# A change to a kernel

A Trainium2 kernel in raw Bass. Each change is traced through the code before it is run; then its result is given, and at the end why.

## The inputs

From the reference program:

~~~python
D_MODEL = 2048
BATCH = 1
SEQ = 256
DEPTH = 1
GRID_W = 64
CTX_LEN = 256
EPS = 1e-6
A_WIDTH = D_MODEL // 2
A_HEAD = 64
A_HEADS = A_WIDTH // A_HEAD
A_DECAY_RANK = 64
A_ICLR_RANK = 64
A_LN_EPS = 64e-5
B_WIDTH = D_MODEL // 2
B_HEADS = 4
B_KEY = B_WIDTH // 2
B_DK = B_KEY // B_HEADS
B_DV = B_WIDTH // B_HEADS
B_GATE_RANK = 16
B_GATE_NORM = 16.0
B_CHUNK = 64
IN_SIZES = (3 * A_WIDTH, A_WIDTH, 2 * A_DECAY_RANK, 2 * A_ICLR_RANK,
            B_KEY, B_KEY, B_WIDTH, B_WIDTH, 2 * B_GATE_RANK, D_MODEL, D_MODEL)
P_IN = 3 * A_WIDTH + A_WIDTH + 2 * A_DECAY_RANK + 2 * A_ICLR_RANK + 2 * B_KEY + 2 * B_WIDTH + 2 * B_GATE_RANK + 2 * D_MODEL
_first_inputs = first_inputs
_narrow_inputs = first_inputs
DEPTH_2 = 2
HEAD_DIM = 128
ROPE_THETA = 10000.0
NORM_EPS = 1e-6
A_HEADS_2 = 8
A_WIDTH_2 = A_HEADS_2 * HEAD_DIM
DIL_CONFIGS = ((128, 1), (512, 4), (2048, 16))
B_VDIM = 2 * HEAD_DIM
B_WIDTH_2 = B_HEADS * B_VDIM
Q_BLOCK = 128
C_HEADS = D_MODEL // HEAD_DIM
def setup_inputs(seed=0):
    out = dict(first_inputs(seed))
    for name, value in second_inputs(seed + 1).items():
        if name != "x":
            out[name + "_2"] = value
    return out
def setup_inputs(seed=0):
    import zlib
    import numpy as np
    out = dict(_drawn_inputs(seed))
    spreads = {}
    factors = {'norm_ab_2': 4.393, 'subln_ab_2': 8.0, 'norm_c_2': 8.0, 'final_norm_2': 2.84}
    for name, (base, spread) in spreads.items():
        noise = np.random.default_rng([zlib.crc32(name.encode()), seed]).standard_normal(out[name].shape)
        drawn = base * np.exp(spread * noise) if base else spread * noise
        out[name] = __import__('jax').numpy.asarray(drawn.astype(out[name].dtype))
    for name, factor in factors.items():
        out[name] = (out[name] * factor).astype(out[name].dtype)
    return out
~~~

## The kernel

This version passes the check below. Parts that the changes do not touch are left out, as marked.

~~~python
import itertools
import math
from contextlib import ExitStack
import concourse.bass as bass
from concourse import mybir
F32 = mybir.dt.float32
F32R = mybir.dt.float32r
ALU = mybir.AluOpType
ACT = mybir.ActivationFunctionType
AX = mybir.AxisListType
P = 128
T = 256
# ... lines 13 to 17 left out
C = 64
# ... lines 19 to 38 left out
NARROW = 32
# ... lines 40 to 61 left out
def build(nc, stream, narrow, xT, par, pair_par, gk_w, consts, consts2, outT):
    ctx = ExitStack()
    with ctx:
        def sb(name, cols, dt=F32, parts=P):
            return ctx.enter_context(nc.sbuf_tensor(name, [parts, cols], dt))
# ... lines 67 to 81 left out
        ps = ctx.enter_context(nc.psum_tensor("ps", [P, 8, 512], F32))
# ... lines 83 to 86 left out
            def wait(self, eng, value):
                eng.wait_ge(self.sem, value + self.base)
# ... lines 89 to 125 left out
        def split_hi(act, slot, s):
# ... lines 127 to 135 left out
            nc.scalar.activation(high, raw[slot], ACT.Copy).then_inc(hi_done, 1)
# ... lines 137 to 155 left out
        def parts_copy(act, held, bank):
            return nc.scalar.activation(held, ps[:, bank, T:], ACT.Copy)
        def parts_sum(dve, held, bank):
            return nc.vector.tensor_tensor(ps[:, bank, 0:T], ps[:, bank, 0:T], held, ALU.add)
        def mm_wide(pe, slot, s, bank, hl, k0, first, last, tile_ready=None):
# ... lines 161 to 173 left out
        both = slice(0, 2)
# ... lines 175 to 187 left out
        for s, at in EARLY_AT.items():
# ... lines 189 to 192 left out
        row = W[:, 8192:8448].rearrange("p (q n) -> p q n", q=2)
# ... lines 194 to 334 left out
        def act_row(act, q):
# ... lines 336 to 338 left out
            nc.scalar.activation(row[:, q % 2, :], ps[:, 1 - q % 2, 0:P], ACT.Copy).then_inc(s_row, 1)
# ... lines 340 to 367 left out
        def act_narrow(act, n):
            act.wait_ge(nraw_in[n], 16)
            nc.scalar.activation(nhi[:, n, 0:NW], nraw[n], ACT.Copy).then_inc(nhi_done, 1)
        def act_mod(act):
# ... lines 372 to 378 left out
            nc.scalar.activation(part, ps[:, 7, :], ACT.Copy).then_inc(s_part, 1)
# ... lines 380 to 423 left out
        def pe_lora(pe, kt):
# ... lines 425 to 430 left out
            cols = slice(NARROW * k, NARROW * k + P)
            nc.tensor.matmul(ps[:, 4, :], nhi[:, half, cols], ahi[:, :, kt, :], **ends[0])
            nc.tensor.matmul(ps[:, 4, :], nhi[:, half, cols], alo[:, :, kt, :], start=False, stop=False)
            ins = nc.tensor.matmul(ps[:, 4, :], nlo[:, half, cols], ahi[:, :, kt, :], **ends[1])
# ... lines 435 to 444 left out
        def act_lora(act):
# ... lines 446 to 452 left out
            nc.scalar.activation(LWA[:, 1, :], ps[:, 3, :], ACT.Copy).then_inc(s_lcp, 1)
        def pool_narrow(pool, n):
            pool.wait_ge(nhi_done, n + 1)
            nc.gpsimd.tensor_tensor(nlo[:, n, 0:NW], nraw[n], nhi[:, n, 0:NW].bitcast(F32), ALU.subtract).then_inc(nlo_done, 1)
        def pool_lora(pool):
            nc.gpsimd.memset(narrow_pads.bitcast(F32), 0.0).then_inc(s_pads, 1)
            for n in range(2):
                split_lo(pool, 2 * n, 2 * n)
                split_lo(pool, 2 * n + 1, 2 * n + 1)
                pool_narrow(pool, n)
        place = [0]
        def area(cols):
            a = place[0]
            place[0] += cols
            assert place[0] <= WORK, place[0]
            return W[:, a:a + cols]
        YA = area(KT // 2 * T).rearrange("p (k t) -> p k t", t=T)
        dd = "p (d t) -> p d t"
        turns = [area(1024).rearrange(dd, d=2) for _ in range(2)]
        halves = [area(512) for _ in range(2)]
        KA = area(1024).rearrange(dd, d=2)
        assert place[0] == KEYS_AT
        BE = area(1024).rearrange(dd, d=2)
        MB = area(1024).rearrange(dd, d=2)
        YY = area(1024).rearrange(dd, d=2)
        XT = area(1024).rearrange(dd, d=2)
        TA, CW = MB, YY
        YY5 = YY[:, 0, 0:T].rearrange("p (b t) -> p b t", b=2)
        MK = area(1024).rearrange(dd, d=2)
        BKR = area(1024)
        BKR5 = BKR.rearrange("p (h d b c t) -> p h b d c t", h=2, b=2, d=2, c=2)
        tok1 = area(1024)
        tok2 = area(1024)
        BT = tok1.rearrange("p (d c f) -> p d c f", d=2, c=4)
        KTK = tok2.rearrange("p (d c f) -> p d c f", d=2, c=4)
        VT = area(512).rearrange("p (c f) -> p c f", c=4)
        assert place[0] == SUMS_AT
        RR, UU = area(P), area(P)
        SD = area(P).rearrange(dd, d=2)
        ST = area(256).rearrange("p (b d v) -> p b d v", b=2, d=2)
        decays = [area(16).rearrange("p (q d) -> p q d", d=2) for _ in range(2)]
        kck = area(1024)
        kc, kkn = kck[:, 0:512], kck[:, 512:]
        rc, vc = area(256), area(512)
        zt, zs, bon, bonp = area(256), area(256), area(256), area(256)
        pad0 = area(396)
        padk = pad0.rearrange("p (y x) -> p y x", y=6)
        padr = area(396).rearrange("p (y x) -> p y x", y=6)
        padc = area(258)
        params = [area(NPP) for _ in range(2)]
        hpar = area(8)
        ysum, ydev, ytmp, yrs = (tok2[:, T * n:T * n + T] for n in range(4))
        kst_ = small[:, 64:68]
        one = cns[:, CN["one"]].rearrange("p (d t) -> p d t", d=2)
        merge = cns[:, CN["merge"]].rearrange("p (l d t) -> p l d t", l=4, d=2)
        last = cns[:, CN["last"]].rearrange("p (d t) -> p d t", d=2)
        strict = cns[:, CN["strict"]].rearrange("p (d t) -> p d t", d=2)
        incl = cns[:, CN["incl"]].rearrange("p (d t) -> p d t", d=2)
        eye = cns[:, CN["eye"]]
        keep = cns[:, CN["keep"]]
        ORDER = ((4, 5, 6, 7, 0, 1, 2, 3), (7, 6, 5, 4, 3, 2, 1, 0))
        LEVELS = 5
        names = ("pst_in:16 hp:3 pad_k:2 pad_v:2 pad_r:1 conv_k:12 conv_v:12 conv_r:9 kk:1 kksq:1 "
                 "nrm_mm:1 lnn:1 rsn:1 kkn_ok:1 lora_mm:4 tw_ok:2 ta_ok:2 logw:1 cw:2 exps:2 ar_ok:4 dec_ok:3 "
# ... lines 517 to 523 stand in the diff
        def pair_unit(j, n):
            return S_PAIR + j * U_PAIR + n
        def sp_pairs(sp):
            for i in range(PAIRS):
                if i < 2:
                    sp.dma_start(params[i], pair_par[i]).then_inc(R["pst_in"].sem, 16)
                for n in range(0 if i else 5, U_PAIR):
                    s = pair_unit(i, n)
                    sp.wait_ge(lo_done, s - RING + 1)
                    load_unit(sp, s % RING, U_BASE + s)
        def side(n):
            return slice(C * n, C * n + C)
        def quarter(n, d):
            return slice(C * n + H * d, C * n + H * d + H)
        def cell(h, a, b=0):
            o = (h * 4 + a * 2 + b) * C
            return slice(o, o + C)
        def chunk(c):
            return slice(C * c, C * c + C)
        H = C // 2
        def cell_x(d, h, a, e):
            o = (((h * 2 + a) * 2 + d) * 2 + e) * C
            return slice(o, o + C)
        def spaced(x, n):
            return x.rearrange("p (q g m) -> p q g m", g=16, m=1 << n)
        def halved(x, n, d):
            return x.rearrange("p (q two m) -> p q two m", two=2, m=1 << n)[:, :, d, :]
        def pieces(pe, s, out, sel, k0, per):
            high, low = parts_of(s)
            pe.wait_ge(lo_done, s + 1)
            for k in range(UK):
                mh, ml = ahi[:, sel, k0 + k, :], alo[:, sel, k0 + k, :]
                nc.tensor.matmul(out, high[:, k, :], mh, start=k0 + k == 0, stop=False)
                nc.tensor.matmul(out, high[:, k, :], ml, start=False, stop=False)
                ins = nc.tensor.matmul(out, low[:, k, :], mh, start=False, stop=k0 + k == KT - 1)
                if k == UK - 1:
                    ins.then_inc(unit_used, 1)
                if (k + 1) % per == 0:
                    yield
        def key_bank(j):
            return 1 if j else 5
        def proj(pe, j):
            def tile(n, out, sel, per):
                for u in range(2):
                    yield from pieces(pe, pair_unit(j, n + u), out, sel, UK * u, per)
            if j:
                R["pad_v"].wait(pe, 2 * j)
            else:
                pe.wait_ge(s_root, 1)
            yield from tile(0, ps[:, key_bank(j), :], both, 1)
            if j:
                R["bonp_ok"].wait(pe, j)
            yield from tile(2, ps[:, 0, 0:T], 0, 2)
            if j:
                R["pad_k"].wait(pe, 2 * j + 2)
            yield from tile(4, ps[:, 1, :], both, 1)
            R["lnn"].wait(pe, j + 1)
            yield from tile(6, ps[:, 0, 0:T], 0, 2)
        def gla_first(pe):
            R["pad_v"].wait(pe, 2 * PAIRS)
            for u in range(2):
                yield from pieces(pe, S_GLA + u, ps[:, 1, :], both, UK * u, 1)
            R["bonp_ok"].wait(pe, PAIRS)
            for n in range(2):
                for u in range(2):
                    yield from pieces(pe, S_GLA + 2 + 2 * n + u, ps[:, 0, T * n:T * n + T], 0, UK * u, 2)
            for u in range(2):
                yield from pieces(pe, S_GLA + 6 + u, ps[:, 2, :], both, UK * u, 1)
        def pe_lora_out(pe, j, a):
            for d in range(2):
                nc.tensor.matmul(ps[:, 6 + d, :], params[j % 2][side(d), PP_W2 + P * a:PP_W2 + P * a + P],
                                 LWA[side(d), a, :], start=True, stop=True).then_inc(R["lora_mm"].sem, 1)
        def head_sum(out, high, low):
            nc.tensor.matmul(out, headr, high, start=True, stop=False)
            return nc.tensor.matmul(out, headr, low, start=False, stop=True)
        def pe_knorm(pe, j):
            if not j:
                R["headr"].wait(pe, 1)
            R["ksl"].wait(pe, j + 1)
            R["pad_r"].wait(pe, j + 1)
            head_sum(ps[:, 0, :], key_hi, key_lo).then_inc(R["nrm_mm"].sem, 1)
        def both_ways(q):
            for d in range(2):
                c = ORDER[d][q]
                for h in range(2):
# ... lines 609 to 616 stand in the diff
            def fill(n):
                for _ in range(n):
                    next(feed, None)
            def square(left, right, bank):
                for d in range(2):
                    for c in range(8):
                        for h in range(2):
                            ins = nc.tensor.matmul(ps[side(c % 2), bank + h, cell(d, c // 4, c // 2 % 2)],
                                                   left[side(h), d, chunk(c)], right[side(h), d, chunk(c)],
                                                   start=True, stop=True)
                return ins
            def keys(h):
                for d in range(2):
                    for c in range(8):
                        ins = nc.tensor.matmul(ps[side(c % 2), 7, cell(d, c // 4, c // 2 % 2)],
                                               KA[side(h), d, chunk(c)], AL[side(h), d, chunk(c)], start=True, stop=True)
                ins.then_inc(R["prod_k"].sem, 1)
            def queries(h):
                for kind, vec in enumerate((BE, KA)):
                    for d in range(2):
                        for c in range(4):
                            o = ((d * 2 + kind) * 2 + c // 2) * C
                            ins = nc.tensor.matmul(ps[side(c % 2), 7, o:o + C], vec[side(h), d, chunk(c)],
                                                   RHO[side(h), d, chunk(c)], start=True, stop=True)
                ins.then_inc(R["prod_q"].sem, 1)
            def merged(lv, d):
                for h, a, e, b in cells():
                    o = (h * 2 + a) * H
                    ins = nc.tensor.matmul(ps[side(e), 2 + 2 * d + b, o:o + H], MB[side(b), d, cell(h, a, e)],
                                           halved(X[side(b), cell_x(d, h, a, e)], lv, d), start=True, stop=True)
                ins.then_inc(R["y_mm"].sem, 1)
            def merged_last():
                for h, a, e, b, d in itertools.product(range(2), repeat=5):
                    o, m, x = (h * 2 + a) * H, cell(h, a, e).start + H * (1 - d), cell_x(d, h, a, e).start + H * d
                    p = quarter(b, d)
                    ins = nc.tensor.matmul(ps[quarter(e, 1 - d), 2 + b, o:o + H], MB[p, d, m:m + H], X[p, x:x + H],
                                           start=True, stop=True)
                ins.then_inc(R["y_mm"].sem, 1)
            def grown(lv, d):
                for h, a, b, e in cells():
                    y = ((b * 2 + h) * 2 + a) * H
                    ins = nc.tensor.matmul(spaced(ps[side(b), 2 + 2 * d + e, :], lv)[:, :, h * 2 + a, :],
                                           XT[side(e), d, cell(h, a, b)],
                                           YY[side(e), d, y:y + H].rearrange("p (q m) -> p q m", m=1 << lv),
                                           start=True, stop=True)
                ins.then_inc(R["x_mm"].sem, 1)
            def grown_last():
                for h, a, b, e, d in itertools.product(range(2), repeat=5):
                    o, y = ((h * 2 + a) * 2 + b) * H, (h * 2 + a) * H
                    x = cell(h, a, b).start + H * (1 - d)
                    p = quarter(e, 1 - d)
                    ins = nc.tensor.matmul(ps[quarter(e, d), 4, o:o + H], YY5[p, b, y:y + H], XT[p, d, x:x + H],
                                           start=True, stop=True)
                ins.then_inc(R["xtf_mm"].sem, 1)
            def turn_tiles(lv):
                R["xt_ev"].wait(pe, i * 10 + 2 * lv - 2)
                if lv == 2 and i:
                    R["lnv"].wait(pe, i)
                for d, t, b in itertools.product(range(2), range(4), range(2)):
                    o, x = C * (4 * d + t), P * (t * 2 + d)
                    ins = nc.tensor.transpose(ps[:, (6, 0)[b], o:o + C], X[side(b), x:x + P], ident[side(b), side(b)])
                ins.then_inc(R["t_mm"].sem, 2)
            def turn(lv, d):
                if d:
# ... lines 681 to 690 left out
            def to_tokens(lv):
                if lv == 1:
                    turned(BE[:, 0, :]).then_inc(R["bt_mm"].sem, 1)
                elif lv == 2:
                    R["ev_mk"].wait(pe, i * 2 + 1)
                    turned(BE[:, 1, :]).then_inc(R["bt_mm"].sem, 1)
                elif lv == 3:
                    R["ev_mk"].wait(pe, i * 2 + 2)
                    turned(KA[:, 0, :]).then_inc(R["kt_mm"].sem, 1)
                elif lv == 4:
                    R["ev_q"].wait(pe, i * 2 + 1)
                    turned(KA[:, 1, :]).then_inc(R["kt_mm"].sem, 1)
                else:
                    R["ev_q"].wait(pe, i * 2 + 2)
                    R["conv_v"].wait(pe, i * 12 + 12)
                    turned(vc).then_inc(R["vt_mm"].sem, 1)
            def products(lv):
                if lv == 1:
                    R["bt_ok"].wait(pe, i * 2 + 1)
                    keys(0)
                elif lv == 2:
                    R["bt_ok"].wait(pe, i * 2 + 2)
                    keys(1)
                elif lv == 3:
                    R["kt_ok"].wait(pe, i * 2 + 1)
                    R["rho_ok"].wait(pe, i + 1)
                    queries(0)
                elif lv == 4:
                    R["kt_ok"].wait(pe, i * 2 + 2)
                    queries(1)
            R["be_ok"].wait(pe, i + 1)
            R["ar_ok"].wait(pe, i * 4 + 4)
            square(BE, AL, 2).then_inc(R["prod_b"].sem, 1)
            fill(1)
            square(AL, BE, 4).then_inc(R["prod_a"].sem, 1)
            fill(2)
            pe.addr_align(256, offset=100, max_nops=0)
            R["ka_ok"].wait(pe, i + 1)
            R["zc"].wait(pe, i + 1)
            if i:
                R["ml"].wait(pe, i)
                head_sum(ps[:, 0, 0:T], sum_hi, sum_lo).then_inc(R["mean_mm"].sem, 1)
            fill(2)
            R["ev_mb"].wait(pe, i * 2 + 2)
            for lv in range(1, LEVELS):
                for d in range(2):
                    if lv == 1:
                        R["ev_x"].wait(pe, i * 2 + d + 1)
                    else:
                        R["x_up"].wait(pe, i * 8 + (lv - 2) * 2 + d + 1)
                    merged(lv, d)
                if lv == 1:
                    turn(lv, 0)
                else:
                    turn_tiles(lv)
                fill(1)
                to_tokens(lv)
                if lv == 1:
                    turn(lv, 1)
                    if i:
                        R["dsq"].wait(pe, i)
                        head_sum(ps[:, 0, T:], sum_hi, sum_lo).then_inc(R["var_mm"].sem, 1)
                fill(1)
                R["xt_ev"].wait(pe, i * 10 + lv * 2)
                for d in range(2):
                    R["y_ev"].wait(pe, i * 9 + (lv - 1) * 2 + d + 1)
                    grown(lv, d)
                products(lv)
            fill(1)
            R["x_up"].wait(pe, i * 8 + 8)
            merged_last()
            turn_tiles(LEVELS)
            to_tokens(LEVELS)
            fill(2)
            R["xt_ev"].wait(pe, i * 10 + 10)
            R["bl"].wait(pe, i + 1)
            head_sum(ps[:, 0, 0:T], sum_hi, sum_lo).then_inc(R["bonus_mm"].sem, 1)
            R["y_ev"].wait(pe, i * 9 + 9)
            grown_last()
        def pe_scan(pe, i, feed):
            j = i + 1
            AL, RHO = turns[i % 2], halves[i % 2].rearrange(dd, d=2)
            def fill(n):
                for _ in range(n):
                    next(feed, None)
            def taken_in(q):
                for d, h, tile, b, a, e, cols in both_ways(q):
                    ins = nc.tensor.matmul(ps[side(e), 2 + h, 0:C], MK[side(b), d, cell(h, a, e)], VT[side(b), tile, side(h)],
                                           start=True, stop=q == 0, skip_group_check=True)
                return ins
            fills = FILL if j < PAIRS else FILL_LAST
            R["vt_ok"].wait(pe, i + 1)
            taken_in(0).then_inc(R["rhs_mm"].sem, 1)
            if j < PAIRS:
                R["hp"].wait(pe, j * 3 + 3)
                pe_lora_out(pe, j, 0)
            for q in range(8):
                old = ST[:, q % 2]
                if q:
                    R["taken"].wait(pe, i * 7 + q)
                    R["st_ok"].wait(pe, i * 13 + 2 * q - 1)
                    for d, h, tile, b, a, e, cols in both_ways(q):
                        ins = nc.tensor.matmul(ps[side(e), 2 + h, 0:C], AL[side(h), d, cols], old[side(h), d],
                                               start=False, stop=True, skip_group_check=True)
                    ins.then_inc(R["rhs_mm"].sem, 1)
                fill(fills[q][0])
                if q == 4 and j < PAIRS:
                    R["ta_ok"].wait(pe, j * 2 + 2)
                R["rhs_ev"].wait(pe, i * 8 + q + 1)
# ... lines 800 to 817 stand in the diff
                    pe_lora_out(pe, j, 1)
                R["u_ev"].wait(pe, i * 8 + q + 1)
                if q < 7:
                    for d, h, tile, b, a, e, cols in both_ways(q):
# ... lines 822 to 833 stand in the diff
                        ins.then_inc(R["out_mm"].sem, 1)
                if q == 2 and j < PAIRS:
                    pe_knorm(pe, j)
                fill(fills[q][2])
        def pe_pairs(pe, first):
            for _ in range(2):
                next(first)
            R["hp"].wait(pe, 3)
            pe.wait_ge(s_lcp, 1)
            pe_lora_out(pe, 0, 0)
            for _ in range(4):
                next(first)
            pe.wait_ge(s_lcp, 2)
            R["tw_ok"].wait(pe, 2)
            pe_lora_out(pe, 0, 1)
            for _ in range(14):
                next(first)
            pe_knorm(pe, 0)
            for _ in first:
                pass
            for i in range(PAIRS):
                feed = proj(pe, i + 1) if i + 1 < PAIRS else gla_first(pe)
                pe_inverse(pe, i, feed)
                pe_scan(pe, i, feed)
            return feed
        def image(bank):
            return ps[:, bank, 0:T].rearrange("p (y x) -> p y x", y=4)
        def act_hi(act, j, n):
            s = pair_unit(j, n)
            split_hi(act, s % RING, s)
        def act_tanh_w(act, j):
            if j:
                R["xtf"].wait(act, j * 2)
            for d in range(2):
                R["lora_mm"].wait(act, j * 4 + d + 1)
                nc.scalar.activation(turns[j % 2][:, d, :], ps[:, 6 + d, :], ACT.Tanh, bias=hpar[:, d:d + 1],
                                     scale=0.5).then_inc(R["tw_ok"].sem, 1)
        def act_tanh_a(act, j):
            for d in range(2):
                R["lora_mm"].wait(act, j * 4 + 2 + d + 1)
                nc.scalar.activation(TA[:, d, :], ps[:, 6 + d, :], ACT.Tanh, bias=hpar[:, 2 + d:3 + d],
                                     scale=0.5).then_inc(R["ta_ok"].sem, 1)
        def act_pad_k(act, j):
            act.wait_ge(unit_used, pair_unit(j, 2))
            if j:
                R["conv_v"].wait(act, j * 12)
            nc.scalar.activation(padk[:, 1:5, 1:65], image(key_bank(j)), ACT.Copy).then_inc(R["pad_k"].sem, 1)
            nc.scalar.activation(padc[:, 1:257], ps[:, key_bank(j), T:], ACT.Copy).then_inc(R["pad_k"].sem, 1)
        def act_pad_r(act, j):
            act.wait_ge(unit_used, pair_unit(j, 4))
            if j:
                R["conv_r"].wait(act, j * 9)
            nc.scalar.activation(padr[:, 1:5, 1:65], image(0), ACT.Copy).then_inc(R["pad_r"].sem, 1)
        def act_pad_v(act, j):
            act.wait_ge(unit_used, pair_unit(j, 6))
            R["conv_k"].wait(act, j * 12 + 12)
            nc.scalar.activation(padk[:, 1:5, 1:65], image(1), ACT.Copy).then_inc(R["pad_v"].sem, 1)
            nc.scalar.activation(padc[:, 1:257], ps[:, 1, T:], ACT.Copy).then_inc(R["pad_v"].sem, 1)
        def act_exp_neg(act, j):
            R["cw"].wait(act, j * 2 + 2)
            if j:
                R["kt_mm"].wait(act, 2 * j)
            nc.scalar.activation(KA, CW, ACT.Exp, scale=-1.0).then_inc(R["exps"].sem, 1)
        def act_exp(act, j):
            R["exps"].wait(act, j * 2 + 1)
            nc.scalar.activation(CW, CW, ACT.Exp).then_inc(R["exps"].sem, 1)
        def act_ksq(act, j):
# ... lines 901 to 905 left out
            nc.scalar.activation(key_hi, halves[j % 2], ACT.Copy).then_inc(R["ksh"].sem, 1)
        def act_ysum(act, i):
            R["out_mm"].wait(act, i + 1)
            nc.scalar.activation(ysum, ps[:, 6, 0:T], ACT.Copy).then_inc(R["ys1"].sem, 1)
# ... lines 910 to 918 left out
        def act_var_ln(act, i, bank=0):
# ... lines 920 to 924 left out
        def act_inverse(act, i):
            def turned(lv, n):
                R["t_mm"].wait(act, i * 10 + (lv - 1) * 2 + n + 1)
                if lv == 1:
                    nc.scalar.activation(XT[:, n, :], ps[:, 6, :], ACT.Copy).then_inc(R["xt_ev"].sem, 1)
                else:
                    out = XT.rearrange("p d (c b t) -> p (d c) b t", b=2, t=C)[:, :, n, :]
                    nc.scalar.activation(out, ps[:, (6, 0)[n], :].rearrange("p (c t) -> p c t", t=C), ACT.Copy)\
                        .then_inc(R["xt_ev"].sem, 1)
            def token_beta(d):
                R["bt_mm"].wait(act, i * 2 + d + 1)
                nc.scalar.activation(tok1[:, 512 * d:512 * d + 512], ps[:, 7, :], ACT.Copy).then_inc(R["bt_ok"].sem, 1)
            def token_key(d):
                R["kt_mm"].wait(act, i * 2 + d + 1)
                nc.scalar.activation(tok2[:, 512 * d:512 * d + 512], ps[:, 7, :], ACT.Copy).then_inc(R["kt_ok"].sem, 1)
            if i:
                act_ysum(act, i - 1)
            act.wait_ge(unit_used, pair_unit(i, 8))
            R["z_ok"].wait(act, i)
            nc.scalar.activation(zt, ps[:, 0, 0:T], ACT.Copy).then_inc(R["zc"].sem, 1)
            if i:
                R["ys_ok"].wait(act, i)
                nc.scalar.activation(sum_hi, ysum, ACT.Copy).then_inc(R["mh"].sem, 1)
                act_hi(act, i + 1, 3)
                R["dev_ok"].wait(act, i)
                nc.scalar.activation(sum_hi, ydev, ACT.Square, scale=0.125).then_inc(R["vh"].sem, 1)
            else:
                R["ev_x"].wait(act, 2)
                act_hi(act, 1, 1)
                act_hi(act, 1, 2)
            turned(1, 0)
            turned(1, 1)
            token_beta(0)
            if i:
                act_var_ln(act, i - 1)
                act_var_exp(act, i - 1)
            else:
                act_hi(act, 1, 3)
            turned(2, 0)
            turned(2, 1)
            R["bon_ok"].wait(act, i + 1)
            nc.scalar.activation(sum_hi, bon, ACT.Copy).then_inc(R["bh"].sem, 1)
            token_beta(1)
            turned(3, 0)
            turned(3, 1)
            R["pair_done"].wait(act, i)
            if 1 <= i < PAIRS - 1:
                act.dma_start(params[(i + 1) % 2], pair_par[i + 1]).then_inc(R["pst_in"].sem, 16)
            if i == PAIRS - 1:
                R["ar_ok"].wait(act, 4 * PAIRS)
                R["kd2"].wait(act, PAIRS)
                act.dma_start(gkw_all[0:32, :], gk_w.rearrange("r d n -> r (d n)")).then_inc(G["gw_in"].sem, 16)
            token_key(0)
            act_hi(act, i + 1, 4)
            turned(4, 0)
            turned(4, 1)
            token_key(1)
            R["zc"].wait(act, i + 1)
            nc.scalar.activation(zs, zt, ACT.Tanh, scale=0.5).then_inc(R["tz"].sem, 1)
            turned(5, 0)
            R["vt_mm"].wait(act, i + 1)
            nc.scalar.activation(VT, ps[:, 7, :].rearrange("p (c f) -> p c f", c=4), ACT.Copy).then_inc(R["vt_ok"].sem, 1)
            turned(5, 1)
        def act_scan(act, i):
            j = i + 1
            def rhs(q):
                R["rhs_mm"].wait(act, i * 8 + q + 1)
                nc.scalar.activation(RR.rearrange("p (h v) -> p h v", h=2), ps[:, 2:4, 0:C], ACT.Copy)\
                    .then_inc(R["rhs_ev"].sem, 1)
                if 0 < q < 7:
                    kept(q)
            def kept(q):
                R["st_ok"].wait(act, i * 13 + 2 * q - 1)
                for d in range(2):
                    nc.scalar.activation(SD[:, d, :], ST[:, q % 2, d, :], ACT.Copy, scale=decays[i % 2][:, q, d:d + 1])\
# ... lines 1000 to 1006 stand in the diff
                    rhs(q)
                    solved(q)
                    if q % 2 == 0:
                        act_hi(act, j, 5 + q // 2)
                return
            rhs(0)
            act_pad_k(act, j)
            solved(0)
            act_tanh_w(act, j)
            rhs(1)
            act_hi(act, j, 5)
            solved(1)
            act_tanh_a(act, j)
            rhs(2)
            act_ksq(act, j)
            solved(2)
            act_pad_r(act, j)
            act_hi(act, j, 6)
            rhs(3)
            act_norm_ln(act, j)
            solved(3)
            act_norm_exp(act, j)
            act_exp_neg(act, j)
            rhs(4)
            act_exp(act, j)
            solved(4)
            act_hi(act, j, 7)
            rhs(5)
            act_hi(act, j + 1, 0)
            solved(5)
            rhs(6)
            act_pad_v(act, j)
            solved(6)
            act_hi(act, j + 1, 1)
            rhs(7)
            act_hi(act, j + 1, 2)
            solved(7)
        def act_pairs(act):
            R["pad_zero"].wait(act, 3)
            act_pad_k(act, 0)
            act_tanh_w(act, 0)
            act_hi(act, 0, 5)
            nc.scalar.activation(LG[:, :], ps[0:32, 4, :], ACT.Copy).then_inc(s_lcp, 1)
            act_exp_neg(act, 0)
            act_tanh_a(act, 0)
            act_exp(act, 0)
            act_hi(act, 0, 6)
            act_pad_r(act, 0)
            act_hi(act, 0, 7)
            act.wait_ge(s_masks, 16)
            nc.scalar.activation(headr, headw, ACT.Copy).then_inc(R["headr"].sem, 1)
            act_ksq(act, 0)
            R["kconst"].wait(act, 3)
            act_norm_ln(act, 0)
            act_norm_exp(act, 0)
            act_hi(act, 1, 0)
            act_pad_v(act, 0)
            for i in range(PAIRS):
                act_inverse(act, i)
                act_scan(act, i)
        def pool_pairs(pool):
            pool.wait_ge(mod_used, U_MOD)
            nc.gpsimd.memset(padk, 0.0).then_inc(R["pad_zero"].sem, 1)
            nc.gpsimd.memset(padr, 0.0).then_inc(R["pad_zero"].sem, 1)
# ... lines 1071 to 1132 left out
        def dve_conv_v(dve, j):
            if j:
                R["vt_mm"].wait(dve, j)
# ... lines 1136 to 1147 left out
        def dve_beta(dve, j):
            R["kkn_ok"].wait(dve, j + 1)
            R["ta_ok"].wait(dve, j * 2 + 2)
            if j:
                R["bt_mm"].wait(dve, 2 * j)
# ... lines 1153 to 1202 left out
        def dve_ydev(dve, i, bank=0):
# ... lines 1204 to 1222 left out
        def dve_inverse(dve, i, conv_v):
# ... lines 1224 to 1298 left out
            for d, rows in enumerate((last[:, 1, C - 1:C], last[:, 0, 0:1])):
                xt = halved(XT[:, d, :], LEVELS, 1 - d)
# ... lines 1301 to 1304 left out
        def dve_scan(dve, i):
# ... lines 1306 to 1308 left out
            def state(q):
                R["s_mm"].wait(dve, i * 7 + q + 1)
                if q == 0:
                    nc.vector.tensor_tensor(ST[:, 1], ps[:, 4:6, 0:C],
                                            decays[i % 2][:, 0, :].unsqueeze(2).broadcast_to([P, 2, C]), ALU.mult)\
                        .then_inc(R["st_ok"].sem, 1)
                else:
                    R["kept"].wait(dve, i * 12 + 2 * q)
                    for d in range(2):
                        nc.vector.scalar_tensor_tensor(ST[:, (q + 1) % 2, d, :], ps[:, 4 + d, 0:C],
                                                       decays[i % 2][:, q, d:d + 1], SD[:, d, :], ALU.mult, ALU.add)\
                            .then_inc(R["st_ok"].sem, 1)
# ... lines 1321 to 1405 left out
        names = ("gw_in=16 gw_ok:2 gk_mm:2 vf_ok:2 gabs:2 gexp:1 gln:1 gl1:2 gl2:1 gc:2 dif:2 eq:1 ekn:1 eks:1 dec:2 "
                 "qd_ok:1 ki_ok:1 ks_ok:1 att_mm:1 at_ok:2 vt_mm:1 vt_ok:1 kst_mm:1 kst_ok:1 ds_mm:4 "
                 "suf:4 st_ok:8 o_step:3 o_mm:1 tz:2 z_ok:2 sq:1 ms_mm:1 lns:1 rs:1 y1:2 head_done:1 const=6")
# ... lines 1409 to 1422 left out
        def y_high(act, n):
            k = Y_PARTS[n]
            nc.scalar.activation(ahi[:, 1, k, :], y16[:, k, :], ACT.Copy).then_inc(M["yhi"].sem, 1)
# ... lines 1426 to 1450 left out
        def pe_gla(pe, feed):
            for i in range(GH):
# ... lines 1453 to 1459 left out
                else:
# ... lines 1461 to 1463 left out
                    G["st_ok"].wait(pe, 8 * i)
# ... lines 1465 to 1485 left out
                ins.then_inc(G["vt_mm"].sem, 1)
# ... lines 1487 to 1494 left out
                G["vt_ok"].wait(pe, i + 1)
# ... lines 1496 to 1499 left out
                for m in range(2):
                    for d in range(2):
                        for c in range(2):
                            o = m * T + P * c
                            nc.tensor.matmul(ps[:, 0, o:o + P], VTG[:, c, m * P:m * P + P], AT[:, d, c],
                                             start=m == 0 and d == 0 and c == 0, stop=False, skip_group_check=True)
# ... lines 1506 to 1511 left out
                def addition(q):
                    if q >= 5:
                        G["st_ok"].wait(pe, i * 8 + 2 * (q - 4))
# ... lines 1515 to 1522 left out
                for q in range(4, 8):
                    if q < 6:
                        addition(q + 1)
                    G["st_ok"].wait(pe, i * 8 + 2 * (q - 3))
                    for d in range(2):
                        c = ORDER[d][q]
                        for m in range(2):
                            o = m * T + C * c
                            ins = nc.tensor.matmul(ps[:, 0, o:o + C], SG[:, q % 2, d, m * P:m * P + P],
                                                   QD[:, d, C * c:C * c + C], start=False, stop=q == 7 and d == 1,
                                                   skip_group_check=True)
# ... lines 1534 to 1542 left out
        def act_gla(act):
            for i in range(GH):
# ... lines 1545 to 1548 left out
                def values(n):
                    act.wait_ge(unit_used, S_GLA + i * U_GLA + (2, 10)[n])
                    if i:
                        G["vt_mm"].wait(act, i)
                    nc.scalar.activation(VF[:, 512 * n:512 * n + 512], ps[:, (1, 3)[n], :], ACT.Copy).then_inc(G["vf_ok"].sem, 1)
# ... lines 1554 to 1598 left out
                G["vt_mm"].wait(act, i + 1)
                nc.scalar.activation(VTG.rearrange("p c f -> p (c f)"), ps[:, 5:7, :].rearrange("p b n -> p (b n)"),
                                     ACT.Copy).then_inc(G["vt_ok"].sem, 1)
                G["kst_mm"].wait(act, i + 1)
                nc.scalar.activation(KST.rearrange("p d c f -> p (d c f)"), ps[:, 2:4, :].rearrange("p b n -> p (b n)"),
                                     ACT.Copy).then_inc(G["kst_ok"].sem, 1)
# ... lines 1605 to 1629 left out
        def dve_gla(dve):
# ... lines 1631 to 1635 left out
            for i in range(GH):
# ... lines 1637 to 1693 left out
                for q in range(3, 7):
# ... lines 1695 to 1697 left out
                    for d in range(2):
# ... lines 1699 to 1701 left out
                        if q == 3:
                            nc.vector.tensor_copy(new, add).then_inc(G["st_ok"].sem, 1)
                        else:
                            G["st_ok"].wait(dve, i * 8 + 2 * (q - 4) + d + 1)
                            nc.vector.scalar_tensor_tensor(new, SG[:, q % 2, d, :], DEC[:, d, c:c + 1], add,
                                                           ALU.mult, ALU.add).then_inc(G["st_ok"].sem, 1)
# ... lines 1708 to 1737 left out
        def varea(cols):
            a = vplace[0]
            vplace[0] += cols
            assert vplace[0] <= 5648, vplace[0]
            return V[:, a:a + cols]
# ... lines 1743 to 1747 left out
        def pe_merge(pe):
            G["z_ok"].wait(pe, 2 * GH)
            G["st_ok"].wait(pe, GH * 8)
# ... lines 1751 to 1767 left out
        def act_merge(act):
            with act.Fori(0, KT // 2) as i:
# ... lines 1770 to 1772 left out
                for n in range(2):
# ... lines 1774 to 1790 left out
                    nc.scalar.activation(mhi[:, bass.ds(2 * i + n, 1), :].rearrange("p a t -> p (a t)"), mx[:, n, :],
                                         ACT.Copy).then_inc(M["mhi"].sem, 1)
# ... lines 1793 to 1983 left out
        def darea(cols):
            a = dplace[0]
            dplace[0] += cols
            assert dplace[0] <= 8192, dplace[0]
            return VD[:, a:a + cols]
# ... lines 1989 to 2079 left out
        def head_phase(name, base, heads, maskname, y0, out, ready, scale, pe_between, residual):
            A = counts(name, ("copy:4 part:4 rot:4 t2:2 t1:2 qk:2 s_mm sm mx nm p rc pn pt_mm pt_ok vf vt_mm vt_ok o_mm zs tz "
                                                 "zz y yhi done xr"), heads)
            mask = cns2[:, CN2[maskname]]
            def pe_(pe):
# ... lines 2085 to 2088 left out
                def body(i, more):
# ... lines 2090 to 2093 left out
                    nc.tensor.matmul(ps[:, 3, P:3 * P], qk[:, P:T], qk[:, T:], start=True, stop=True)\
                        .then_inc(A["s_mm"].sem, 1)
# ... lines 2096 to 2100 left out
                    ins.then_inc(A["vt_mm"].sem, 1)
# ... lines 2102 to 2107 left out
                    A["vt_ok"].wait(pe, i + 1)
# ... lines 2109 to 2122 left out
            def act_(act):
                with act.Fori(0, heads) as i:
# ... lines 2125 to 2127 left out
                    for b in range(2):
# ... lines 2129 to 2132 left out
                        for h in range(2):
                            nc.scalar.activation(ps[64 * h:64 * h + 64, b, T:], ps[64 - 64 * h:128 - 64 * h, b, 0:T], ACT.Copy)\
# ... lines 2135 to 2148 left out
                    A["vt_mm"].wait(act, i + 1)
                    nc.scalar.activation(vt.rearrange("p c f -> p (c f)"), ps[:, 5, 0:T], ACT.Copy).then_inc(A["vt_ok"].sem, 1)
                    A["pt_mm"].wait(act, i + 1)
                    nc.scalar.activation(pt, ps[:, 4, 0:3 * P], ACT.Copy).then_inc(A["pt_ok"].sem, 1)
# ... lines 2153 to 2156 left out
                    nc.scalar.activation(ahi[:, 1, bass.ds(i + y0, 1), :].rearrange("p a t -> p (a t)"), yv, ACT.Copy)\
                        .then_inc(A["yhi"].sem, 1)
                    hi(9, 10)
            def dve_(dve):
                def body(i, first=False):
# ... lines 2162 to 2180 left out
                    A["s_mm"].wait(dve, i + 1)
# ... lines 2182 to 2231 left out
        def diff_phase(name, base, heads, y0, scale):
            names = ("copy:8 part:8 rot:8 t2:4 t1:4 qk:4 s_mm:2 sm:2 mx:4 nm:4 p:4 rc:1 rl:1 pn:4 pd:2 pt_mm:1 pt_ok:1 vf:1 vt_mm:1 "
                     "vt_ok:1 o_mm:1 zs:1 tz:1 zz:1 sq:1 ms_mm:1 lns:1 rs:1 y1:1 y2:2 yhi:1 done:1")
# ... lines 2235 to 2239 left out
            def pe_(pe):
                def unit(i, k, k0):
                    mm_wide(pe, (base + k) % RING, i * U_DIFF + (base + k), 0, acts[:, :, 0], k0, k0 == 0, k0 > 0)
                def body(i, more):
# ... lines 2244 to 2254 left out
                    for b in range(2):
                        q, k = qk2[:, 0, b * T:b * T + T], qk2[:, 1, b * T:b * T + T]
                        nc.tensor.matmul(ps[:, 4 + b, 0:P], q[:, 0:P], k[:, 0:P], start=True, stop=True)
                        nc.tensor.matmul(ps[:, 4 + b, P:3 * P], q[:, P:], k, start=True, stop=True)\
                            .then_inc(B["s_mm"].sem, 1)
# ... lines 2260 to 2266 left out
                    ins.then_inc(B["vt_mm"].sem, 1)
# ... lines 2268 to 2273 left out
                    B["vt_ok"].wait(pe, i + 1)
# ... lines 2275 to 2294 left out
            def act_(act):
                with act.Fori(0, heads) as i:
# ... lines 2297 to 2299 left out
                    def turned(n):
# ... lines 2301 to 2304 left out
                        for h in range(2):
                            nc.scalar.activation(ps[64 * h:64 * h + 64, n, T:], ps[64 - 64 * h:128 - 64 * h, n, 0:T], ACT.Copy)\
# ... lines 2307 to 2331 left out
                    B["vt_mm"].wait(act, i + 1)
                    nc.scalar.activation(vt2.rearrange("p c f -> p (c f)"), ps[:, 7, :], ACT.Copy)\
                        .then_inc(B["vt_ok"].sem, 1)
# ... lines 2335 to 2337 left out
                    nc.scalar.activation(pt, ps[:, 6, 0:3 * P], ACT.Copy).then_inc(B["pt_ok"].sem, 1)
# ... lines 2339 to 2352 left out
                    nc.scalar.activation(ahi[:, 1, bass.ds(2 * i + y0, 2), :].rearrange("p a t -> p (a t)"), yv2, ACT.Copy)\
                        .then_inc(B["yhi"].sem, 1)
                    hi(18)
            def dve_(dve):
                with dve.Fori(0, heads) as i:
# ... lines 2358 to 2369 left out
                    for b in range(2):
                        B["s_mm"].wait(dve, 2 * i + b + 1)
# ... lines 2372 to 2531 left out
    earlier = np.where(back == 0, s < t, s > t)
# ... lines 2533 to 2544 left out
    same = (r128[:, None] // C == r128[None, :] // C)
# ... lines 2546 to 2629 left out
~~~

## The check

Each version is built for the chip and then run in the instruction-level simulator with its race detector on. The run must end, and the outputs must be finite and agree with the reference within bounds. A version can fail by a data race, a semaphore race, a deadlock, NaN or inf, wrong values, a read of memory that it has not written, or a refusal by the build. The simulator fills memory that was never written with NaN and refuses most reads of bytes that still belong to an earlier tile.

## Change 1, to the kernel above

~~~diff
--- before.py
+++ after.py
@@ -517,7 +517,7 @@
                  "be1:1 be_ok:1 kd:1 kd2:1 ka_ok:1 rho_ok:1 bon1:1 bon_ok:1 zc:1 tz:1 z_ok:1 bonus_mm:1 bonp_ok:1 "
                  "prod_b:1 prod_a:1 prod_k:2 prod_q:2 ev_mb:2 ev_x1:2 ev_x:2 ev_mk:2 ev_q:2 "
                  "t_mm:10 xt_ev:10 y_mm:9 y_ev:9 x_mm:8 x_up:8 xtf_mm:1 xtf:2 "
-                 "bt_mm:2 kt_mm:2 vt_mm:1 bt_ok:2 kt_ok:2 vt_ok:1 rhs_mm:8 rhs_ev:8 u_mm:8 u_ev:8 s_mm:7 st_ok:13 "
+                 "bt_mm:2 kt_mm:2 vt_mm:1 bt_ok:2 kt_ok:2 vt_ok:1 rhs_mm:8 rhs_ev:8 u_mm:8 kv_mm:7 u_ev:8 s_mm:7 st_ok:13 "
                  "kept:12 rho_mm:4 taken:7 out_mm:1 ys1:1 ys_ok:1 mean_mm:1 dev_ok:1 dsq:1 var_mm:1 lnv:1 rsv:1 y1:1 y2:1 pair_done:1 "
                  "kconst=3 pad_zero=3 headr=1 ksh:1 ksl:1 mh=7 ml=7 vh=7 ysq=7 bh:1 bl:1")
         R = counts("r", names, PAIRS)
@@ -609,8 +609,8 @@
                     yield d, h, c // 2, c % 2, c // 4, c // 2 % 2, chunk(c)
         def cells():
             return itertools.product(range(2), range(2), range(2), range(2))
-        FILL = ((2, 1, 1),) * 7 + ((2, 2, 0),)
-        FILL_LAST = ((1, 1, 0),) * 8
+        FILL = ((2, 0, 2),) * 7 + ((2, 2, 0),)
+        FILL_LAST = ((1, 0, 1),) * 8
         def pe_inverse(pe, i, feed):
             AL, RHO = turns[i % 2], halves[i % 2].rearrange(dd, d=2)
             X = turns[1 - i % 2].rearrange("p d t -> p (d t)")
@@ -800,18 +800,26 @@
                 if q == 0:
                     R["xtf"].wait(pe, i * 2 + 2)
                 for d, h, tile, b, a, e, cols in both_ways(q):
-                    ins = nc.tensor.matmul(ps[side(b), 2 + h, C:2 * C], XT[side(e), d, cell(h, a, b)], RR[side(e), side(h)],
+                    ins = nc.tensor.matmul(ps[side(b), 5, C + C * h:2 * C + C * h], XT[side(e), d, cell(h, a, b)], RR[side(e), side(h)],
                                            start=True, stop=True)
                 ins.then_inc(R["u_mm"].sem, 1)
+                if q < 7:
+                    for d, h, tile, b, a, e, cols in both_ways(q):
+                        ins = nc.tensor.matmul(ps[side(h), 4 + d, 0:C], KTK[side(b), d, tile, side(h)], VT[side(b), tile, side(h)],
+                                               start=True, stop=False, skip_group_check=True)
+                    ins.then_inc(R["kv_mm"].sem, 1)
                 if q >= 4:
                     for d, h, tile, b, a, e, cols in both_ways(q):
                         ins = nc.tensor.matmul(ps[side(h), 6 + d, cols], old[side(h), d], RHO[side(h), d, cols],
                                                start=q == 4, stop=False, skip_group_check=True)
                     ins.then_inc(R["rho_mm"].sem, 1)
                 if q < 7:
+                    taken_in(q + 1).then_inc(R["taken"].sem, 1)
+                if q >= 4:
+                    R["rho_mm"].wait(pe, i * 4 + q - 3)
                     for d, h, tile, b, a, e, cols in both_ways(q):
-                        nc.tensor.matmul(ps[side(h), 4 + d, 0:C], KTK[side(b), d, tile, side(h)], VT[side(b), tile, side(h)],
-                                         start=True, stop=False, skip_group_check=True)
+                        nc.tensor.matmul(ps[side(h), 6 + d, cols], VT[side(b), tile, side(h)], BKR5[side(b), h, 1, d, tile],
+                                         start=False, stop=False, skip_group_check=True)
                 fill(fills[q][1])
                 if q == 1 and j < PAIRS:
                     R["tw_ok"].wait(pe, j * 2 + 2)
@@ -822,12 +830,8 @@
                         ins = nc.tensor.matmul(ps[side(h), 4 + d, 0:C], BT[side(b), d, tile, side(h)], UU[side(b), side(h)],
                                                start=False, stop=True, skip_group_check=True)
                     ins.then_inc(R["s_mm"].sem, 1)
-                    taken_in(q + 1).then_inc(R["taken"].sem, 1)
                 if q >= 4:
-                    R["rho_mm"].wait(pe, i * 4 + q - 3)
                     for d, h, tile, b, a, e, cols in both_ways(q):
-                        nc.tensor.matmul(ps[side(h), 6 + d, cols], VT[side(b), tile, side(h)], BKR5[side(b), h, 1, d, tile],
-                                         start=False, stop=False, skip_group_check=True)
                         ins = nc.tensor.matmul(ps[side(h), 6 + d, cols], UU[side(b), side(h)], BKR5[side(b), h, 0, d, tile],
                                                start=False, stop=q == 7, skip_group_check=True)
                     if q == 7:
@@ -1000,7 +1004,9 @@
                         .then_inc(R["kept"].sem, 1)
             def solved(q):
                 R["u_mm"].wait(act, i * 8 + q + 1)
-                nc.scalar.activation(UU.rearrange("p (h v) -> p h v", h=2), ps[:, 2:4, C:2 * C], ACT.Copy)\
+                if q < 7:
+                    R["kv_mm"].wait(act, i * 7 + q + 1)
+                nc.scalar.activation(UU, ps[:, 5, C:3 * C], ACT.Copy)\
                     .then_inc(R["u_ev"].sem, 1)
             if j == PAIRS:
                 for q in range(8):
~~~

### Trace

1. The diff, hunk by hunk.
   - `names`: adds semaphore count `kv_mm:7`.
   - `FILL` goes from (2,1,1) to (2,0,2), and `FILL_LAST` from (1,1,0) to (1,0,1).
   - `pe_scan`, solve product: the output moves from `ps[side(b), 2 + h, C:2 * C]` (banks 2, 3) to `ps[side(b), 5, C + C * h:...]` (bank 5, columns 64 to 191).
   - `pe_scan`, KTK x VT product: moved directly after the solve product, increments `kv_mm`. Banks 4, 5, columns 0 to 63.
   - `pe_scan`: `taken_in(q + 1)` (banks 2, 3, columns 0 to 63) and the VT x BKR5 product (banks 6, 7) move ahead of the `u_ev` wait.
   - `solved`: waits also for `kv_mm` when q < 7 and copies `ps[:, 5, C:3 * C]` into `UU`.

2. Indices. `ORDER` gives chunks (4,7) at q=0, (5,6) at q=1, (0,3) at q=4 and (3,0) at q=7 for d=0,1. Thus b=c%2 is (0,1), (1,0), (0,1), (1,0), and e=c//2%2 is (0,1), (0,1), (0,1), (1,0). For every q the two directions use opposite halves for both b and e. The solve product covers all 128 partitions and 128 columns of bank 5. `UU` is an `area(P)`, so both sides of the copy are [128,128], and column 64h+v matches `UU[side(b), side(h)]`. Shape and layout close.

3. Does the solve product at q+1 overwrite or collide with the DVE read of `ps[:, 4:6, 0:C]` by `state(q)`? `st_ok` gains 1 at q=0 and 2 at each later q, so state(q) ends at 2q+1. At step q+1 PE waits `i * 13 + 2 * q - 1` with its own q, which is that 2q+1. The wait precedes the solve product. At q=7 it asks for 13, all of them. At q=0 bank 5 was last used by `grown`, and `R["x_up"].wait(pe, i * 8 + 8)` closes that.

4. Does ACT read bank 5 while PE writes it? After the solve product, PE's next bank 5 writer is KTK x VT, and ACT waits `kv_mm` at i*7+q+1. The next after that is BT x UU, behind `R["u_ev"].wait(pe, i * 8 + q + 1)`. At q=7 there is no KTK product, `kv_mm` is not awaited, and the next pair's `square(AL, BE, 4)` follows the u_ev wait. PE writes between use banks 2, 3, 6, 7 and, in the fills, 0 and 1. No collision.

5. Do the has_written bits in bank 5 survive for the state sum? The solve product has `start=True` and clears bank 5's bits, and KTK x VT then starts its own group on columns 0 to 63, clearing bits only, so the solve data stays. BT x UU with `start=False` finds the bits set by KTK x VT and adds. The next solve product comes after BT x UU. This group holds.

6. The same question for banks 2 and 3, which the solve product has left. The helper reads `start=q == 0, skip_group_check=True`, with q its own argument, so `taken_in(1)` to `taken_in(7)` all issue `start=False`. The Trainium skill's PSUM page states that a matmul without first_mm overwrites where the bit is clear and adds where it is set, and that first_mm clears the whole 2 KiB bank on the quadrants written.
   - Before the change: at q=0, `taken_in(0)` sets the bits of columns 0 to 63 in banks 2, 3. The solve product, `start=True` at columns 64 to 127 of the same banks on both halves, clears them. `taken_in(1)` therefore overwrites.
   - After the change: `taken_in(0)` sets the bits, ACT copies to `RR`, the solve product clears bank 5 only. KTK x VT clears banks 4, 5. `taken_in(1)` meets set bits and adds onto the right-hand side of q=0.

7. Is there any other clearing of banks 2, 3 between? `proj` writes banks 0, 1. `gla_first` reaches bank 2 only after 16+16 yields, and the last pair makes 16 nexts in the inverse and 8*(1+0+1)=16 in the scan, so bank 2 is not reached. `pe_lora_out` uses banks 6, 7, `pe_knorm` bank 0. ACT's copy cannot change the bits. None clears them.

8. The values: at q=1, half e=0 holds chunk 4's right-hand side, and the product for chunk 5 is added to it; then `AL` x `old` adds again. `rhs(1)` copies r0+r1 into `RR` instead of r1. By q=7 the sum holds contributions of all eight steps. `UU`, the states and banks 6, 7 all take it in. The next pair begins afresh, since its `square` starts banks 2, 3, but repeats the fault. The added terms are ordinary finite products; nothing printed makes them inf at once.

9. Can `taken_in(q + 1)`, issued earlier, overtake ACT's read of the right-hand side? `R["rhs_ev"].wait(pe, i * 8 + q + 1)` stands before the solve product, so the read is over. `solved` no longer reads banks 2, 3. `taken` still rises 7 times per pair. Closed.

10. Moved VT x BKR5: at q=4 the rho product has `start=True` on bank 6+d, half h, and the `rho_mm` wait follows it. Later columns meet clear bits at the rho product and set ones at VT x BKR5. The order of addition in each output stays rho product, VT x BKR5, UU x BKR5. Closed.

11. Could the new fills deadlock? One full pair needs 16+8+16+8=48 nexts. The inverse gives 1+2+2+8+1+2=16, the scan 7*4+4=32. `act_pad_r` needs unit 4, 24 nexts; at `pe_knorm` the count is 16+8+2=26. `act_pad_v` needs 40 before `u_ev` of q=6; the count is 16+24+2=42. The 41st waits `lnn`, given in ACT's q=3 stretch. `kv_mm` follows the solve product with no wait between. No cycle appears.

12. The semaphore total and how `counts` assigns bases lie in left-out lines; nothing printed shows a limit crossed.

13. Ordering, banks and waits all close. The fault that remains is certain on every schedule: moving the solve product took away the `start=True` that cleared banks 2 and 3, so `taken_in(q + 1)` accumulates on the previous step's right-hand side from q=1 on. The chip and simulator raise no error for this. The forecast is finite but wrong values.

Verdict before the run: it gives wrong values (chance of passing: 4 in 100).

### Result

The version failed with a data race.

~~~text
PsumBankConflict: PSUM bank conflict (core 0): PE WRITE(ps) and the earlier PE WRITE(ps) both use PSUM bank 5, partitions 0-31, and nothing orders them: the earlier instruction is PE instruction #1489 and engine PE is only synchronized with PE instructions through #1473. PSUM collision: two Tensor Engine matmuls from different row tiles (stationary operands at SBUF partitions 0 and 64, tiling mode 64x64) write the same PSUM bank quadrant (partitions 0-63 and 0-63) without ordering. The PE array runs different row tiles of one tiling mode concurrently; on trn2 this is NRT error 1004 (PSUM_COLLISION) at 4 or more fp32 columns per matmul and silently wrong sums at 1-2 columns.
Prior Instruction I-9093 :  PE Matmult out=[dt.float32@ps_set+2688:[[4096, 64], [1, 64]]] in=[dt.float32@W_set+14912:[[20000, 64], [1, 64]], dt.float32@W_set+9600:[[20000, 64], [1, 64]]] start_tensor_calc=True stop_tensor_calc=True tile_size=(64, 64) tile_position=(0, 0) 
Current Instruction I-9098 :  PE Matmult out=[dt.float32@ps_set+2560:[[4096, 64], [1, 64]]] in=[dt.float32@W_set+1294720:[[20000, 64], [1, 64]], dt.float32@W_set+1294208:[[20000, 64], [1, 64]]] start_tensor_calc=True stop_tensor_calc=False tile_size=(64, 64) tile_position=(64, 0) 
~~~

## Trying a fix

The earlier write, I-9093 at `ps` offset 2688, is bank 5, column 128: the relocated solve product with d=0, h=1, b=e=0 and its operands at partition 0. I-9098 at 2560 is bank 5, column 0: `KTK` x `VT` with d=1, h=0, b=1 and operands at 1294720 and 1294208, hence partition 64. At q=0 chunks 4 and 7 give exactly that pair. Different row tiles may run together, and both write partitions 0 to 63. The change put the solve product into bank 5 directly before this product; ACT's wait on `kv_mm` orders only the reader. PE itself must see the solve product complete, so the repair waits on `u_mm` inside `if q < 7`. At q=7 no `KTK` product follows, and BT x UU already stands behind `u_ev`.

~~~diff
--- before.py
+++ after.py
@@ -805,4 +805,5 @@
                 ins.then_inc(R["u_mm"].sem, 1)
                 if q < 7:
+                    R["u_mm"].wait(pe, i * 8 + q + 1)
                     for d, h, tile, b, a, e, cols in both_ways(q):
                         ins = nc.tensor.matmul(ps[side(h), 4 + d, 0:C], KTK[side(b), d, tile, side(h)], VT[side(b), tile, side(h)],
~~~

The wait counts the increment on the last solve matmul, which PE has already issued, so it orders the row tiles without a cycle. Other moved writes stand behind `rhs_ev`, `rho_mm` or `st_ok`. `taken_in` is printed with `start=True`, so banks 2 and 3 are overwritten at each step and the values should hold. The remaining risk is left-out code and ACT's read of bank 5 beside an open group in other columns. Chance of passing: 87 in 100.

The patched version passed the check.

The pass confirms that the `u_mm` wait supplies the order the detector missed and that the values agree with `taken_in` as printed; the patched version was not run on a chip. It cures the fault: PE now holds the `KTK` product until the solve product completes. It gives up only the overlap of the solve product with the `KTK` product and what PE issues behind it, for q below 7. All the moves of the change stay, and the printed lines show no other place to mend.

## Why change 1 failed

The rule is in the message and on the Trainium skill's PSUM page: writes from different row tiles may not be in one bank and quadrant at the same time, and software must order them. The page gives error 1004 at four or more columns; these matmuls have 64, so a chip can meet the error. Before the change the solve product wrote banks 2 and 3 and KTK x VT wrote banks 4 and 5, so the two never shared a bank.

The trace in hindsight. The miss is at step 4. Its answer about ACT's read holds, and it named KTK x VT as "PE's next bank 5 writer", but it tested only ACT's read against that product and never compared the two PE writes. Step 2 already held e and b, and `XT[side(e), ...]` beside `KTK[side(b), ...]` shows different row tiles in one bank; the outputs, at `side(b)` and at `side(h)` for both values of h, share partitions. The waits that PE makes on its own semaphores, `R["taken"].wait(pe, ...)` and `R["rho_mm"].wait(pe, ...)`, stand where the row tile changes in one bank, and would have shown the rule. Step 13's "Ordering, banks and waits all close" is therefore false.

Step 6, the ground of the forecast, misquotes the helper as `start=q == 0`. The code prints `start=True, stop=q == 0`. Each `taken_in` clears the bits itself and overwrites, so the accumulation that steps 6 and 8 describe, and that step 13 calls certain, does not exist. The patched version leaves `taken_in` as it was and passes with right values.

To carry over. When a change moves a matmul's output into another PSUM bank, list the other matmuls near it that write that bank and compare the start partitions of their stationary operands and the quadrants that they write. Different row tiles of one tiling mode that write one quadrant of the bank need a completion wait or an explicit drain between them, even on one TensorE queue. The solve product itself uses both row tiles in bank 5 with no wait, since at each step its two directions write opposite halves of the partitions. Copy the start flag from the code before reasoning about has_written bits.
